# A change to a kernel

A Trainium2 kernel in raw Bass. Each change is traced through the code before it is run; then its result is given, and at the end why.

## The inputs

From the reference program:

~~~python
D_MODEL = 1024
BATCH = 1
SEQ = 256
DEPTH = 2
A_HEADS = 16
A_KV_HEADS = 4
A_HEAD_DIM = 64
A_REP = A_HEADS // A_KV_HEADS
IDX_HEADS = 8
IDX_DIM = 64
IDX_TOPK_MAX = 256
Q_BLOCK = 128
A_Q = A_HEADS * A_HEAD_DIM
A_KV = A_KV_HEADS * A_HEAD_DIM
A_IN = A_Q + 2 * A_KV + IDX_HEADS * IDX_DIM + IDX_DIM + IDX_HEADS
A_SPLITS = (A_Q, A_Q + A_KV, A_Q + 2 * A_KV, A_Q + 2 * A_KV + IDX_HEADS * IDX_DIM,
            A_Q + 2 * A_KV + IDX_HEADS * IDX_DIM + IDX_DIM)
B_HEADS = 4
B_DK = D_MODEL // 2 // B_HEADS
B_DV = D_MODEL // B_HEADS
B_GATE_RANK = 16
B_GATE_TAU = 16.0
B_CHUNK = 64
B_QK = B_HEADS * B_DK
B_V = B_HEADS * B_DV
B_IN = 2 * B_QK + 2 * B_V + B_GATE_RANK
B_SPLITS = (B_QK, 2 * B_QK, 2 * B_QK + B_V, 2 * B_QK + 2 * B_V)
D_FF = 4 * D_MODEL
ROPE_THETA = 500000.0
ROT_DIM = A_HEAD_DIM // 4
LN_EPS = 1e-5
RMS_EPS = 1e-6
DN_ALPHA = (2 * DEPTH) ** 0.25
DN_BETA = (8 * DEPTH) ** -0.25
N_A_LAYERS = (DEPTH + 1) // 2
N_B_LAYERS = DEPTH // 2
DEPTH_2 = 1
def setup_inputs(seed=0):
    out = dict(first_inputs(seed))
    for name, value in second_inputs(seed + 1).items():
        if name != "x":
            out[name + "_2"] = value
    return out
def setup_inputs(seed=0):
    import zlib
    import numpy as np
    out = dict(_drawn_inputs(seed))
    spreads = {}
    factors = {'b_b_a': 4.426,
     'b_g_norm': 8.0,
     'b_fgt_2': 32.856,
     'lam_q1_2': 4.431,
     'lam_k1_2': 3.186,
     'lam_k2_2': 2.822,
     'diff_norm_2': 2.768,
     'b_glu_2': 7.302,
     'conv_dw_b_2': 3.971,
     'conv_ln_g_2': 2.797,
     'conv_ln_b_2': 8.0,
     'b_gate_2': 8.0,
     'ffn_dw_b_2': 3.892}
    for name, (base, spread) in spreads.items():
        noise = np.random.default_rng([zlib.crc32(name.encode()), seed]).standard_normal(out[name].shape)
        drawn = base * np.exp(spread * noise) if base else spread * noise
        out[name] = __import__('jax').numpy.asarray(drawn.astype(out[name].dtype))
    for name, factor in factors.items():
        out[name] = (out[name] * factor).astype(out[name].dtype)
    return out
~~~

## The kernel

This version passes the check below. Parts that the changes do not touch are left out, as marked.

~~~python
import numpy as np
import concourse.bass as bass
from concourse import mybir
from concourse.alu_op_type import AluOpType as ALU
from contextlib import ExitStack
P = 128
S = 256
D = 1024
DB = D // P
RING = 4
UT = 16
UW = UT * P
AHEAD = 3
# ... lines 14 to 20 left out
FB = 22
# ... lines 22 to 30 left out
UNITS = [("iq", 2), ("k", 1), ("v", 1), ("q", 4), ("ao", 4),
# ... lines 32 to 39 left out
COUNT = dict(UNITS)
U0 = {}
NU = 0
for _name, _n in UNITS:
    U0[_name] = NU
# ... lines 45 to 47 left out
def plan():
    job, last, n = {}, {}, [0]
    def add(name, i=0, unit=None, banks=1):
# ... lines 51 to 57 left out
    def norm(name, mean=False):
        if mean:
            add(name + "_mean")
        add(name + "_sq"); add(name + "_rstd")
# ... lines 62 to 116 left out
JOB, LAST = plan()
# ... lines 118 to 156 left out
def build(nc, units_d, x_d, mem_d, pos_d, vec_d, const_d, narrow_a_d, narrow_b_d, narrow_f_d, w_a2_d, b_fgt_d, lam_d, out_d):
# ... lines 158 to 161 left out
    with ctx:
        def sem(name):
            return ctx.enter_context(nc.semaphore(name))
        def sbuf(name, shape, dt=f32, where=ctx):
            return where.enter_context(nc.sbuf_tensor(name, shape, dt))
        raw = [sbuf(f"raw{i}", [P, UW]) for i in range(RING)]
        whi = [sbuf(f"whi{i}", [P, UW], f32r) for i in range(RING)]
        wlo = [sbuf(f"wlo{i}", [P, UW], f32r) for i in range(RING)]
        h = sbuf("h", [P, DB, S])
        z = sbuf("z", [P, DB, S])
        sbuf("ahead_of_x", [P, 16])
        xh = sbuf("xh", [P, DB, S], f32r)
        xl = sbuf("xl", [P, DB, S], f32r)
        sbuf("behind_x", [P, 40])
        consts = sbuf("consts", [P, NC])
        vec = sbuf("vec", [P, NV])
        hvec = sbuf("hvec", [P, 32 + 8 + 1])
# ... lines 179 to 184 stand in the diff
        def vcol(name, i=0):
            return vec[:, COL[name] + i:COL[name] + i + 1]
        ident, ones = const("ident"), const("ones", 0, P)
        lg = [sbuf(f"lg{i}", [P, 2, S]) for i in range(2)]
        pr = [sbuf(f"pr{i}", [P, 2, S]) for i in range(2)]
        pT = [sbuf(f"pT{i}", [P, 4, P]) for i in range(2)]
        nmax = sbuf("nmax", [P, 2, 2])
        rsum = sbuf("rsum", [P, 2, 2])
        rinv = sbuf("rinv", [P, 2])
        squares_of = pr + lg
        shsq = pT[0][0:1, 0:2, :].rearrange("p a s -> p (a s)")
        def stage(*tensors):
            with ExitStack() as own:
                return [sbuf(t[0], t[1], t[2] if len(t) > 2 else f32, own) for t in tensors]
# ... lines 199 to 236 left out
        lin = [ctx.enter_context(nc.psum_tensor(f"lin{i}", [P, 2, S], f32)) for i in range(RING)]
# ... lines 238 to 242 left out
        job_done = sem("job_done")
        evac = [sem(f"evac{i}") for i in range(RING)]
# ... lines 245 to 257 left out
        z_summed, centered, squared, normed = sem("z_summed"), sem("centered"), sem("squared"), sem("normed")
        shifted, near_squared, near_added, shift_squared = sem("shifted"), sem("near_squared"), sem("near_added"), sem("shift_squared")
        paired, scaled, inv_ready = sem("paired"), sem("scaled"), sem("inv_ready")
# ... lines 261 to 272 left out
        def counts(events):
            n, out = 0, {}
            for name, k in events:
                out[name] = n
                n += k
# ... lines 278 to 290 stand in the diff
        SUMMED = {ln: 8 * i for ln, i in LN.items()}
        NEAR = counts([("ln0", 5), ("ln1", 6), ("ln2", 5), ("ln3", 6)])
        ADDED = {ln: 5 * i for ln, i in LN.items()}
        def per(n, g, step):
            return n if g is None else n + g * step
        def low_ready(eng, u, g=None):
            if u in POOL_LOWS:
                eng.wait_ge(pool_lo_ready, u - POOL_LOWS[0] + 1)
            elif u in DMA_LOWS:
# ... lines 300 to 302 left out
        def evacuated(eng, j, g=None):
            eng.wait_ge(evac[j % RING], per(j // RING + 1, g, 1))
        def filled(eng, j, g=None):
            eng.wait_ge(job_done, per(j + 1, g, RING))
# ... lines 307 to 309 left out
            def link(self, ins):
                ins.then_inc(self.sem, 1)
                self.n += 1
                self.eng.wait_ge(self.sem, per(self.n, self.g, self.step))
# ... lines 314 to 322 left out
        UNITS_ATT = [("D", j, t) for j in range(4) for t in range(2)] \
# ... lines 324 to 336 left out
        def att_scores(u, m):
            bank, at = (m, 0) if UNITS_ATT[u][0] == "D" else (u % 2, S * m)
# ... lines 339 to 341 left out
        block = ctx.enter_context(nc.Block())
        @block.sync
        def _(sp):
# ... lines 345 to 362 left out
            for c in range(4):
                sp.wait_ge(normed, NORMED["post_ffn"] + c + 1)
# ... lines 365 to 386 left out
        def _(pe):
            mm = nc.tensor.matmul
            def bank(j, g=None):
                if j >= RING:
                    evacuated(pe, j - RING, g)
                return lin[j % RING]
# ... lines 393 to 400 left out
            def unit_up(u, j, g=None):
# ... lines 402 to 406 left out
                last.then_inc(job_done, 1)
            def unit_first(u, j, event, g=None):
# ... lines 409 to 427 left out
                with_low(3).then_inc(job_done, 1)
            def near_sum(ln):
                pe.wait_ge(z_summed, SUMMED[ln] + 4)
                mm(bank(JOB[ln + "_shift", 0])[:, 0, :], ones, zsum[:], start=True, stop=True).then_inc(job_done, 1)
            def unit_narrow(u, j, ln=None, two_jobs=False):
                arrived(u)
                for m in range(2):
# ... lines 435 to 438 left out
                    if m or two_jobs:
                        last.then_inc(job_done, 1)
# ... lines 441 to 447 left out
            def unit_down(u, j, first, g=None, ln=None):
                arrived(u, g)
                o = bank(j, g)
                for k in range(UT):
                    if ln and k == UT // 2:
                        near_sum(ln)
                    if first is not None and k % 2 == 0:
                        pe.wait_ge(flo, first + k // 2 + 1)
                    last = three(o[:, 0, :], tile(u, k), (fh[:, k, :], fl[:, k, :]), k == 0, k == UT - 1)
                last.then_inc(job_done, 1)
            def unit_tok(u, j):
# ... lines 459 to 464 left out
                last.then_inc(job_done, 1)
            def unit_wide(u, j, a):
                arrived(u)
                for b in range(2):
                    o = bank(j + b)
# ... lines 470 to 472 left out
                    last.then_inc(job_done, 1)
            def ups(name, event=None):
                for i in range(COUNT[name]):
                    if event and i == 0:
                        unit_first(U0[name], JOB[name, 0], event)
                    else:
                        unit_up(U0[name] + i, JOB[name, i])
            def have(event, n=4):
                pe.wait_ge(split_lo, SPLIT[event] + n)
# ... lines 482 to 496 stand in the diff
                    else:
# ... lines 498 to 504 stand in the diff
                for n in range(heads):
                    for t in range(2):
                        col = 2 * (i * heads + n) + t
                        last = mm(o[:, n, t * P:(t + 1) * P], inv[:, col:col + 1].broadcast_to([P, P]), ident, start=True, stop=True)
                last.then_inc(job_done, 1)
            def norm(name, idle=6):
                keep_warm(idle)
                square_sum(name)
                keep_warm(2)
                spread(name)
                keep_warm(11)
            def layer_norm(name):
                keep_warm(5)
                pe.wait_ge(z_summed, SUMMED[name] + DB)
                mm(bank(JOB[name + "_mean", 0])[:, 0, :], ones, zsum[:], start=True, stop=True).then_inc(job_done, 1)
                pe.wait_ge(near_added, ADDED[name] + 5)
                o = bank(JOB[name + "_sq", 0])
                token_sum(o, 0, squares_of[0][:, 0, :], True, False)
                keep_warm(1)
# ... lines 524 to 530 stand in the diff
                keep_warm(8)
            def att_logits(u):
                k, i, t = UNITS_ATT[u]
                if free_after(u, "FX"):
                    pe.wait_ge(neg_ready, free_after(u, "FX"))
                for m in range(2):
                    o = att_scores(u, m)
                    w = att_keys(u, m)
                    q = slice((m if t is None else t) * P, (m if t is None else t) * P + P)
                    if k == "D":
                        r = slice(64 * m, 64 * m + 64)
                        last = mm(o, aqT[r, i, q], akT[r, i, 0:w], start=True, stop=True)
                    else:
                        last = mm(o, xqT[:, i, q], xkT[:, i, :], start=True, stop=True)
                last.then_inc(lg_ready, 1)
            def forget_logits(u):
                pe.wait_ge(neg_ready, u)
                i = UNITS_ATT[u][1]
                for m in range(2):
# ... lines 550 to 554 left out
                    for e in range(2):
                        r, col = slice(64 * e, 64 * e + 8), 64 * e + i + e
# ... lines 557 to 602 left out
            def pair_scores(p):
# ... lines 604 to 606 left out
                for m in range(2):
                    w, q = P * (m + 1), slice(m * P, m * P + P)
                    for e in range(2):
# ... lines 610 to 612 left out
                        if m:
                            last.then_inc(job_done, 1)
# ... lines 615 to 644 left out
            last.then_inc(job_done, 1)
# ... lines 646 to 651 left out
            last.then_inc(job_done, 1)
            def rope(r, raw_jobs, src):
# ... lines 654 to 657 left out
                mm(o[:, 0:n, :], const("perm"), src, start=True, stop=True).then_inc(job_done, 1)
# ... lines 659 to 663 left out
            for i in range(6):
# ... lines 665 to 673 left out
                last.then_inc(job_done, 1)
# ... lines 675 to 716 left out
            pe.wait_ge(normed, NORMED["ln1"] + 4)
# ... lines 718 to 720 left out
            last.then_inc(job_done, 1)
            evacuated(pe, JOB["alow", 0])
            for i in range(2):
# ... lines 724 to 727 left out
                last.then_inc(job_done, 1)
            def level(l):
# ... lines 730 to 738 left out
                last.then_inc(job_done, 1)
            def states():
# ... lines 741 to 744 left out
                for c in range(3):
                    t, r = c // 2, slice(64 * (c % 2), 64 * (c % 2) + 64)
                    for i in range(2):
# ... lines 748 to 751 left out
                        last.then_inc(state_psum if c else job_done, 1)
# ... lines 753 to 782 left out
            for i in range(4):
                if i == 3:
                    pe.wait_ge(kd_ready, 1)
                    for t in range(2):
# ... lines 787 to 789 left out
                        last.then_inc(job_done, 1)
# ... lines 791 to 798 left out
                if l == 2:
                    states()
            in_chunks()
            unit_up(U0["gr"] + 3, JOB["gr", 3])
            o = bank(JOB["gla_sq", 0])
# ... lines 804 to 810 stand in the diff
                spread("gla", i, 2)
            keep_warm(9)
            narrow_units("go", "ln2", "go")
            layer_norm("ln2")
            mlp(1)
            norm("pre_mix")
            ups("aq", "mix")
            pe.wait_ge(mix_loaded, 48)
            o = bank(JOB["fg", 0])
            for k in range(DB):
                last = mm(o[0:8, 0, :], narrow_f[:, k, :], z[:, k, :], start=k == 0, stop=k == DB - 1)
            last.then_inc(job_done, 1)
# ... lines 823 to 839 left out
            att_step(10, ATT0["D"], 16)
            for i in range(1, 4):
                unit_up(U0["gate0"] + i, JOB["gate0", i])
                att_step(10 + i, ATT0["D"], 16)
                if i == 1:
# ... lines 845 to 851 stand in the diff
                    spread("ya", 1, 2)
            def branch(n, b, i):
                if i == 0:
                    pe.wait_ge(b_lo, 2 * n + 2)
                unit_wide(U0[f"br{b}"] + i, JOB[f"br{b}", i], (bhi, blo))
# ... lines 857 to 864 left out
            for i in range(4):
                unit_up(U0["gate1"] + i, JOB["gate1", i])
                if i == 1:
# ... lines 868 to 871 left out
                    last.then_inc(job_done, 1)
# ... lines 873 to 913 left out
            for c in range(2):
                have("xo", c + 1)
                for b in range(2):
                    for m in range(2):
                        for k in (2 * c, 2 * c + 1):
                            last = three(banks[b][:, m, :], tile(U0["xo"], (2 * b + m) * 4 + k), (xh[:, k, :], xl[:, k, :]), m == k == 0, m == 1 and k == 3)
                    if c:
                        last.then_inc(job_done, 1)
            unit_wide(U0["xo"] + 1, JOB["xo", 1], (xh, xl))
            norm("post_x", 0)
            norm("pre_ffn")
            unit_first(U0["fu"], JOB["fu", 0], "ffn")
            unit_up(U0["fu"] + 1, JOB["fu", 1])
            with pe.Fori(0, (FB - 2) // RING) as g:
                for i in range(2, 2 + RING):
                    unit_up(U0["fu"] + i, JOB["fu", i], g)
            for n in range(DB * FB):
                i, k = divmod(n, FB)
                if n % UT == 0:
                    arrived(U0["fd"] + n // UT)
                if k == 0:
                    o = bank(JOB["fd", i])
                if i == 0:
                    pe.wait_ge(ff_lo, k + 1)
# ... lines 938 to 944 stand in the diff
            chain = Chain(act, act_step)
            eps_ln, eps_rms, one = const("ln_eps"), const("rms_eps"), const("one")
            def two(t, c):
                return t[:, 2 * c:2 * c + 2, :]
            def high_part(u, g=None, used=None):
                if u >= NU:
                    return
                act.wait_ge(raw_full[u % RING], per(16 * (u // RING + 1), g, 16))
                if u >= RING:
                    act.wait_ge(job_done, per(LAST[u - RING] + 1 if used is None else used, g, RING))
                if u in DMA_LOWS:
                    f(wlo[u % RING][:], raw[u % RING][:], ACT.Copy, scale=-1.0).then_inc(negated, 1)
                f(whi[u % RING][:], raw[u % RING][:], ACT.Copy).then_inc(hi_ready, 1)
            def unit(name, i):
                high_part(U0[name] + i + AHEAD)
                filled(act, JOB[name, i])
            def passed(name):
                for i in range(COUNT[name]):
                    high_part(U0[name] + i + AHEAD)
            def copy(name, i, dst, scale=1.0):
                unit(name, i)
                j = JOB[name, i]
                f(dst, lin[j % RING][:], ACT.Copy, scale=scale).then_inc(evac[j % RING], 1)
            def split(event, src, ready, n=4):
                for c in range(n):
                    ready(c)
                    f(two(xh, c), two(src, c), ACT.Copy).then_inc(split_hi, 1)
            def squares(name, src, ready, n=4, bias=None):
                for c in range(n):
                    ready(c)
                    if bias is None:
                        last = f(squares_of[c][:], two(src, c), ACT.Square)
                    else:
                        for m in range(2):
# ... lines 979 to 991 stand in the diff
                return lambda c: act.wait_ge(normed, NORMED[name] + c + 1)
            def is_centered(name, n=4):
                return lambda c: act.wait_ge(centered, CENTERED[name] + c + 1) if c < n - 1 else evacuated(act, JOB[name + "_mean", 0])
            def near_squares(name, ready, blocks):
                ready()
                c, m = blocks[0] // 2, blocks[0] % 2
                f(squares_of[c][:, m:m + len(blocks), :], z[:, blocks[0]:blocks[0] + len(blocks), :], ACT.Square).then_inc(near_squared, 1)
            def is_shifted(name, c):
                return lambda: act.wait_ge(shifted, 4 * LN[name] + 3 + c)
            def layer_norm(name, event, bias):
                j = JOB[name + "_mean", 0]
                filled(act, j)
                f(shsq, lin[j % RING][0:1, 0, :], ACT.Square, scale=D ** -0.5).then_inc(shift_squared, 1)
# ... lines 1005 to 1020 left out
            def att_transposed(u):
# ... lines 1022 to 1025 left out
                f(pT[u % 2][:, 0:n, :], att[2][:, 0:n * P].rearrange("p (n q) -> p n q", q=P), ACT.Copy).then_inc(pT_sb, 1)
            def att_result(u):
# ... lines 1028 to 1032 left out
                f(att_out(u), att[3][:, 0:n * P], ACT.Copy).then_inc(o_done, 2 if k == "F" else 1)
# ... lines 1034 to 1047 left out
            f(iwT[64:72, :], lin[j % RING][64:72, 0, :], ACT.Copy).then_inc(iw_rows, 1)
            for r in (0, 64):
                last = f(ikT[r:r + 64, 0, :], lin[j % RING][0:64, 0, :], ACT.Copy)
            last.then_inc(evac[j % RING], 1)
# ... lines 1052 to 1060 left out
            f(iw[:], lin[j % RING][:, :, 0:8], ACT.Copy, scale=8 ** -0.5).then_inc(evac[j % RING], 1)
            copy("k", 0, kT[:])
            for i in range(6):
# ... lines 1064 to 1069 left out
                f(rbuf[i % 2][:], lin[j % RING][:].rearrange("p a s -> p (a s)"), ACT.Relu, scale=64 ** -0.5).then_inc(evac[j % RING], 1)
            act.wait_ge(roped, 4)
            f(kswap[0:64, :, :], kT[64:128, :, :], ACT.Copy).then_inc(kswapped, 1)
            f(kswap[64:128, :, :], kT[0:64, :, :], ACT.Copy).then_inc(kswapped, 1)
# ... lines 1074 to 1084 left out
            def pair_transposed(p):
# ... lines 1086 to 1088 left out
                f(apT[2 * (p % 2)][:, 0:3, :], att[0][:, 0:3 * P].rearrange("p (n q) -> p n q", q=P), ACT.Copy).then_inc(a_pT_sb[0], 1)
            def pair_result(p):
                act.wait_ge(a_pv_psum, p + 1)
                f(qT[:, p, :], att[2 + p % 2][:, 0:S], ACT.Copy).then_inc(a_done, 1)
# ... lines 1093 to 1113 left out
            def mlp(layer):
                for half in range(2):
                    up, dn = f"up{layer}{half}", f"dn{layer}{half}"
                    base = 8 * (2 * layer + half)
                    with act.Fori(0, 2) as g:
                        for i in range(RING):
# ... lines 1120 to 1122 left out
                            f(relu[i % 2][:], lin[j % RING][:], ACT.Relu).then_inc(evac[j % RING], 1)
                            act.wait_ge(sqr_done, per(base + i + 1, g, RING))
                            f(fh[:, bass.ds(g * 8 + 2 * i, 2), :], sqr[i % 2][:], ACT.Copy).then_inc(fhi, 1)
# ... lines 1126 to 1149 left out
            f(alow[:], lin[j % RING][0:16, 0, :], ACT.Copy).then_inc(evac[j % RING], 1)
# ... lines 1151 to 1161 left out
            for i in range(2):
                f(two(decay, i), two(decay, i), ACT.Ln, bias=one).then_inc(softplus, 1)
            def gla_fill(name, i):
                unit(name, i)
                f(two(rgate, i), lin[JOB[name, i] % RING][:], ACT.Tanh, scale=0.5).then_inc(gr_tanh, 1)
# ... lines 1167 to 1169 left out
            for i in range(4):
# ... lines 1171 to 1176 left out
                elif i == 2:
                    for t in range(2):
                        j = JOB["kd", t]
                        filled(act, j)
                        f(pr[t][:].rearrange("p a s -> p (a s)"), lin[j % RING][:].rearrange("p a s -> p (a s)"), ACT.Copy).then_inc(evac[j % RING], 1)
            for l in range(6):
                if l < 5:
                    level_decay(l + 1)
                if l == 2:
                    for i in range(2):
                        j = JOB["state", i]
                        filled(act, j)
                        f(state0[i], lin[j % RING][:], ACT.Copy).then_inc(evac[j % RING], 1)
# ... lines 1190 to 1193 left out
            for i in range(2):
                for half in range(2):
                    act.wait_ge(gla_out, 2 * i + half + 1)
                    f(qk[:, 4 * i:4 * i + 4, :].rearrange("p b (t c s) -> p b t c s", t=2, c=2)[:, :, :, half, :],
                      att[2 * half + i][:].rearrange("p (b t s) -> p b t s", t=2, s=64), ACT.Copy).then_inc(gla_read, 1)
            for hd in range(4):
                act.wait_ge(gla_read, 2 if hd < 2 else 4)
                f(two(z, hd), two(qk, hd), ACT.Square).then_inc(gla_squared, 1)
# ... lines 1202 to 1218 left out
            f(fc[0:8, :], fc[0:8, :], ACT.Ln, bias=one[0:8, :]).then_inc(fg_soft, 1)
# ... lines 1220 to 1230 left out
            def branch_split(n, src, ready):
                for c in range(2):
                    ready(c)
                    f(two(bhi, c), two(src, c), ACT.Copy).then_inc(b_hi, 1)
            def gates(b, i):
                unit(f"gate{b}", i)
                j = JOB[f"gate{b}", i]
                for m in range(2):
                    col = b * 8 + 2 * i + m
                    last = f(gate[:, 2 * i + m, :], lin[j % RING][:, m, :], ACT.Tanh, scale=0.5, bias=hvec[:, col:col + 1])
                last.then_inc(evac[j % RING], 1)
            for s in range(10):
                if s < 4:
                    unit("c", s)
                    j = JOB["c", s]
                    if s % 2 == 0:
# ... lines 1247 to 1250 left out
                        last.then_inc(evac[j % RING], 1)
                else:
# ... lines 1253 to 1255 left out
                    if i % 3 == 0:
                        if i:
                            evacuated(act, JOB["s", i - 2])
                        f(mtmp[1][:], lin[j % RING][:], ACT.Copy).then_inc(evac[j % RING], 1)
                    elif i % 3 == 2:
                        f(two(sgate, i // 3), lin[j % RING][:], ACT.Copy).then_inc(evac[j % RING], 1)
# ... lines 1262 to 1265 left out
            for i in range(2):
                f(two(z, i), two(aqT, i), ACT.Square).then_inc(ya_squared, 1)
# ... lines 1268 to 1310 left out
            for i in range(4):
# ... lines 1312 to 1314 left out
                if i == 0:
                    squares("mem", memT, lambda c: act.wait_ge(mem_loaded, 16))
            split("mem", memT, is_scaled("mem"))
            squares("post_mix", z, lambda c: evacuated(act, JOB["out", c]))
            copy("xk", 0, two(xkT, 0))
            deviation("post_mix", D, eps_rms)
            copy("xk", 1, two(xkT, 1))
            copy("xv", 0, xv_tok[:, :, 0:S])
            squares("pre_x", h, is_normed("post_mix"))
            deviation("pre_x", D, eps_rms)
            copy("xv", 1, xv_tok[:, :, S:2 * S])
            split("xq", z, is_scaled("pre_x"))
            copy("xq", 0, two(xqT, 0))
            att_step(0, ATT0["X"], 4)
            copy("xq", 1, two(xqT, 1))
# ... lines 1330 to 1342 stand in the diff
            split("ffn", z, is_scaled("pre_ffn"))
            for s in range(FB + 2):
                if s < FB:
                    u = s
                    unit("fu", u)
# ... lines 1348 to 1350 left out
                    f(fpad[u % 2][:, :, 2:], lin[j % RING][:], ACT.Copy).then_inc(evac[j % RING], 1)
                    evacuated(act, j)
                    for m in range(2):
                        b = FB * m + u
                        last = f(fconv[:, u % 2, m, :], fpad[u % 2][:, m, 0:S], ACT.Identity, scale=vcol("ffn_dw_2", b), bias=vcol("ffn_dw_b_2", b))
                    last.then_inc(ff_tap, 1)
                if 1 <= s < FB + 1:
                    u = s - 1
                    act.wait_ge(ff_conv, u + 1)
                    f(fth[:, u % 2, :], fconv[:, u % 2, 0, :], ACT.Tanh, scale=0.5).then_inc(ff_tanh, 1)
                if s >= 2:
                    u = s - 2
                    act.wait_ge(ff_y, u + 1)
# ... lines 1364 to 1370 stand in the diff
            v = nc.vector
            chain = Chain(dve, dve_step)
            link = chain.link
            def two(t, c):
                return t[:, 2 * c:2 * c + 2, :]
            def over(row, n=2):
                return row[:, None, :].broadcast_to([P, n, S])
            def psum(j, g=None):
                filled(dve, j, g)
                return lin[j % RING]
            def read_out(ins, j):
                ins.then_inc(evac[j % RING], 1)
            def low_part(u, g=None):
                if u < NU and u not in DMA_LOWS:
# ... lines 1385 to 1392 left out
            def inverse(name, n=2):
                for c in PAIRS.get(name, ()):
                    dve.wait_ge(squared, SQUARED[name] + c + 1)
# ... lines 1396 to 1399 left out
            def center(name, t, width, n=4):
                j = JOB[name + "_mean", 0]
                p = psum(j)
                for c in range(n):
                    ins = v.scalar_tensor_tensor(out=two(t, c), in0=over(p[:, 0, :]), scalar=-1.0 / width, in1=two(t, c), op0=ALU.mult, op1=ALU.add)
# ... lines 1405 to 1411 left out
            def scale(name, c, src, dst, g_name, i=0):
                j = JOB[name + "_rstd", 0]
                p = psum(j)
                for m in (2 * c, 2 * c + 1):
                    ins = v.scalar_tensor_tensor(out=dst[:, m, :], in0=src[:, m, :], scalar=vcol(g_name, i + m), in1=p[:, 0, :], op0=ALU.mult, op1=ALU.mult)
                if c < 3:
                    ins.then_inc(scaled, 1)
                else:
                    read_out(ins, j)
            def layer_norm(name, layer, event, g_name, b_name):
                def bias(m):
                    return vcol(b_name, DB * layer + m)
                def low_biased(c):
                    dve.wait_ge(split_hi, SPLIT[event] + c + 1)
                    for m in (2 * c, 2 * c + 1):
                        ins = v.scalar_tensor_tensor(out=xl[:, m, :], in0=z[:, m, :], scalar=bias(m), in1=xh[:, m, :].bitcast(f32), op0=ALU.add, op1=ALU.subtract)
# ... lines 1428 to 1431 left out
                for c in range(4):
                    ins = v.scalar_tensor_tensor(out=two(z, c), in0=over(p[:, 0, :]), scalar=-1.0 / D, in1=two(z, c), op0=ALU.mult, op1=ALU.add)
# ... lines 1434 to 1446 left out
                dve.wait_ge(scaled, SCALED[name] + 3)
                evacuated(dve, JOB[name + "_rstd", 0])
                for m in range(DB):
                    ins = v.tensor_scalar(h[:, m, :], z[:, m, :], bias(m), None, ALU.add)
                    if m % 2:
                        ins.then_inc(normed, 1)
                link(v.memset(zsum[:], 0.0))
                dve.wait_ge(normed, NORMED[name] + 4)
# ... lines 1455 to 1457 left out
                    scale(name, c, src, dst, g_name)
                    if c:
                        low(event, dst, c - 1)
                low(event, dst, 3)
            def rms_residual(name, g_name):
# ... lines 1463 to 1477 stand in the diff
                dve.wait_ge(z_summed, n)
            def near_shift(ln, src, alpha):
                j = JOB[ln + "_shift", 0]
                p = psum(j)
                for n, c in enumerate((2, 3, 0, 1)):
                    v.scalar_tensor_tensor(out=two(z, c), in0=over(p[:, 0, :]), scalar=-2.0 / D / (alpha if c >= 2 else 1.0),
                                           in1=two(src if c >= 2 else z, c), op0=ALU.mult, op1=ALU.add).then_inc(shifted, 1)
                read_out(v.scalar_tensor_tensor(out=zsum[:], in0=p[:, 0, :], scalar=-8.0 / D, in1=zsum[:], op0=ALU.mult, op1=ALU.add), j)
                evacuated(dve, j)
                dve.wait_ge(shifted, 4 * LN[ln] + 4)
            def add_squares(ln, n, squares, a, b):
                dve.wait_ge(near_squared, NEAR[ln] + squares)
# ... lines 1490 to 1584 left out
            for i in range(6):
# ... lines 1586 to 1588 left out
                for n, hd in enumerate(heads):
                    first = i in (0, 2) and n == 0
                    ins = v.scalar_tensor_tensor(out=work[:, t, 0:w], in0=rbuf[i % 2][:, n * w:(n + 1) * w], scalar=iw[:, t, hd:hd + 1],
# ... lines 1592 to 1723 left out
            def level_pairs(l):
# ... lines 1725 to 1730 left out
                for side, src in ((0, gkT), (1, gqT)):
                    part = [t.rearrange("p a (n two w) -> p (a n) two w", two=2, w=half)[:, :, side, :] for t in (qk[:, 4 * (l % 2):4 * (l % 2) + 4, :], src[:], decay[:])]
                    ins = v.tensor_tensor(part[0], part[1], part[2], ALU.mult)
# ... lines 1734 to 1758 left out
            def carry(c):
                for i in range(2):
# ... lines 1761 to 1765 left out
                    for n in range(2):
                        hd = 2 * i + n
                        ins = v.scalar_tensor_tensor(out=state_of(c, hd), in0=state_of(c - 1, hd), scalar=b_exp[:, hd, c * 64 + 63:c * 64 + 64],
# ... lines 1769 to 1788 left out
            def gated(hd):
                dve.wait_ge(gla_read, 2 * (hd // 2) + 2)
                for dv in range(2):
                    m = 2 * hd + dv
                    ins = v.scalar_tensor_tensor(out=rgate[:, m, :], in0=rgate[:, m, :], scalar=vcol("b_g_norm", dv), in1=qk[:, m, :], op0=ALU.mult, op1=ALU.mult)
# ... lines 1794 to 1802 left out
            for hd in range(4):
                j = JOB["gla_rstd", hd // 2]
                p = psum(j)
                if hd % 2:
                    ins = v.scalar_tensor_tensor(out=two(qk, hd), in0=two(rgate, hd), scalar=0.5, in1=over(p[:, 1, :]), op0=ALU.mult, op1=ALU.mult)
                    read_out(ins, j)
                else:
                    ins = v.scalar_tensor_tensor(out=two(qk, hd), in0=two(rgate, hd), scalar=0.5, in1=over(p[:, 0, :]), op0=ALU.mult, op1=ALU.mult)
# ... lines 1811 to 1839 left out
            def conv_taps(n0, n1):
                for n in range(n0, min(n1, 4 * CONV_K)):
# ... lines 1842 to 1847 left out
                    else:
                        ins = v.scalar_tensor_tensor(out=conv[:, b, :], in0=x, scalar=w, in1=conv[:, b, :], op0=ALU.mult, op1=ALU.add)
# ... lines 1850 to 1867 left out
            def branch_sum(n, b, i, event=None):
                for c in (2 * i, 2 * i + 1):
# ... lines 1870 to 1875 left out
                    else:
                        ins = v.scalar_tensor_tensor(out=two(z, c), in0=t[:], scalar=0.5, in1=two(z, c), op0=ALU.mult, op1=ALU.add)
# ... lines 1878 to 1882 left out
            for s in range(10):
                next_low(*(("c", s) if s < 4 else ("s", s - 4)))
                if s < 4 and s % 2:
# ... lines 1886 to 1889 left out
                    for m in range(2):
                        b = s - 1 + m
                        ins = v.scalar_tensor_tensor(out=upad[:, b, CPAD:], in0=p[:, m, :], scalar=vcol("b_glu_2", b), in1=mtmp[0][:, m, :], op0=ALU.add, op1=ALU.mult)
# ... lines 1893 to 1908 left out
            for i in range(1, 4):
# ... lines 1910 to 1913 left out
                elif i == 3:
                    for c in range(2):
                        j = JOB["ya_rstd", c]
                        p = psum(j)
                        for n in range(2):
                            hd = 2 * c + n
                            ins = v.scalar_tensor_tensor(out=aqT[:, hd, :], in0=aqT[:, hd, :], scalar=hvec[:, 40:41], in1=p[:, n, :], op0=ALU.mult, op1=ALU.mult)
# ... lines 1921 to 1949 left out
            for b in range(4):
                ins = v.scalar_tensor_tensor(out=conv[:, b, :], in0=conv[:, b, :], scalar=vcol("conv_ln_g_2", b), in1=p[:, 0, :], op0=ALU.mult, op1=ALU.mult)
# ... lines 1952 to 2003 left out
            for s in range(FB + 2):
                if s < FB:
# ... lines 2006 to 2008 left out
                    for m in range(2):
                        x, acc, b = fpad[u % 2][:, m, :], fconv[:, u % 2, m, :], FB * m + u
                        link(v.scalar_tensor_tensor(out=acc, in0=x[:, 1:1 + S], scalar=vcol("ffn_dw_2", 2 * FB + b), in1=acc, op0=ALU.mult, op1=ALU.add))
                        ins = v.scalar_tensor_tensor(out=acc, in0=x[:, 2:2 + S], scalar=vcol("ffn_dw_2", 4 * FB + b), in1=acc, op0=ALU.mult, op1=ALU.add)
# ... lines 2013 to 2015 left out
                if 1 <= s < FB + 1:
# ... lines 2017 to 2026 left out
            low_part(U0["fd"] + AHEAD)
            for i in range(DB):
                j = JOB["fd", i]
                for u in range(U0["fd"] + RING, NU):
# ... lines 2031 to 2037 stand in the diff
    for pair in blocks:
        cols = np.concatenate([np.arange(c, c + P) for c in pair])
        kb = w.shape[0] // P
        out.append(w[:, cols].reshape(kb, P, len(pair), P).transpose(1, 2, 0, 3).reshape(P, -1))
# ... lines 2042 to 2044 left out
def tiles_tok(w, start, n):
    return [w[:, start + i * S:start + (i + 1) * S].reshape(DB, P, S).transpose(1, 0, 2).reshape(P, -1) for i in range(n)]
# ... lines 2047 to 2074 left out
    g["xo"] = tiles_wide(i["w_xo_2"][0])
    g["fu"] = tiles_up(up, [(P * b, P * (FB + b)) for b in range(FB)])
    g["fd"] = np.split(np.concatenate(tiles_down(dn), 1), COUNT["fd"], 1)
# ... lines 2078 to 2107 left out
~~~

## The check

Each version is built for the chip and then run in the instruction-level simulator with its race detector on. The run must end, and the outputs must be finite and agree with the reference within bounds. A version can fail by a data race, a semaphore race, a deadlock, NaN or inf, wrong values, a read of memory that it has not written, or a refusal by the build. The simulator fills memory that was never written with NaN and refuses most reads of bytes that still belong to an earlier tile.

## Change 1, to the kernel above

~~~diff
--- before.py
+++ after.py
@@ -179,6 +179,7 @@
         zsum = sbuf("zsum", [P, S])
         dev = sbuf("dev", [P, 8])
         inv = sbuf("inv", [P, 8])
+        sqrt_ahead = sbuf("sqrt_ahead", [P, 1])
         def const(name, a=0, b=None):
             n = dict(CONSTS)[name]
             return consts[:, CC[name] + a:CC[name] + (n if b is None else b)]
@@ -278,13 +279,13 @@
             return out
         SPLIT = counts([(e, 4) for e in ("x", "ao", "mlp0", "gla", "go", "mlp1", "mix", "out", "mem", "xq")] + [("xo", 2), ("ffn", 4)])
         NORMED = counts([("ln0", 4), ("ln1", 4), ("ln2", 4), ("ln3", 4), ("post_mix", 4), ("post_x", 4), ("post_ffn", 4)])
-        SCALED = counts([(e, 3) for e in ("ln0", "ln1", "ln2", "ln3", "pre_mix", "mem", "pre_x", "pre_ffn")])
+        SCALED = counts([(e, 3) for e in ("ln0", "ln1", "ln2", "ln3", "pre_mix", "mem", "post_mix", "pre_x", "post_x", "pre_ffn", "post_ffn")])
         CENTERED = counts([("conv", 1)])
         LN = {"ln0": 0, "ln1": 1, "ln2": 2, "ln3": 3}
         SQUARED = counts([("pre_mix", 4), ("conv", 2), ("mem", 4),
                           ("post_mix", 4), ("pre_x", 4), ("post_x", 4), ("pre_ffn", 4), ("post_ffn", 4)])
         PAIRS = {"conv": (0, 1), "mem": range(4), "post_mix": range(4),
-                 "post_x": range(4), "post_ffn": range(4)}
+                 }
         PAIRED = counts([(e, len(p)) for e, p in PAIRS.items()])
         INV = counts([(e, 1) for e in ("ln0", "ln1", "gla", "ln2", "ln3", "pre_mix", "ya", "conv", "mem", "post_mix", "pre_x",
                                        "post_x", "pre_ffn", "post_ffn")])
@@ -482,15 +483,16 @@
             def keep_warm(n):
                 for _ in range(n):
                     mm(att[0][:, 0:P], ident, ident, start=True, stop=True)
-            def token_sum(o, col, block, first, last, width=P):
+            def token_sum(o, col, block, first, last, width=8):
                 flat = o[:].rearrange("p a s -> p (a s)")
                 for t in range(2):
                     ins = mm(flat[:, (col + t) * width:(col + t + 1) * width], block[:, t * P:(t + 1) * P], ones[:, 0:width],
                              start=first and t == 0, stop=last and t == 1)
                 return ins
-            def square_sum(name, blocks=DB):
-                o = bank(JOB[name + "_sq", 0])
-                for c in range(blocks // 2):
+            def square_sum(name, blocks=DB, chunks=None):
+                chunks = range(blocks // 2) if chunks is None else chunks
+                o = bank(JOB[name + "_sq", 0]) if 0 in chunks else lin[JOB[name + "_sq", 0] % RING]
+                for c in chunks:
                     added = c in PAIRS.get(name, ())
                     if added:
                         pe.wait_ge(paired, PAIRED[name] + PAIRS[name].index(c) + 1)
@@ -498,7 +500,8 @@
                         pe.wait_ge(squared, SQUARED[name] + c + 1)
                     for n in range(1 if added else 2):
                         last = token_sum(o, 0, squares_of[c][:, n, :], c == n == 0, c == blocks // 2 - 1 and (added or n == 1))
-                last.then_inc(job_done, 1)
+                if blocks // 2 - 1 in chunks:
+                    last.then_inc(job_done, 1)
             def spread(name, i=0, heads=1):
                 pe.wait_ge(inv_ready, INV[name] + 1)
                 o = bank(JOB[name + "_rstd", i])
@@ -524,7 +527,7 @@
                 pe.wait_ge(shift_squared, LN[name] + 1)
                 flat = o[:].rearrange("p a s -> p (a s)")
                 for t in range(2):
-                    last = mm(flat[:, t * P:t * P + 8], shsq[:, t * P:(t + 1) * P], const("neg")[0:1, :], start=False, stop=t == 1)
+                    last = mm(flat[:, t * 8:t * 8 + 8], shsq[:, t * P:(t + 1) * P], const("neg")[0:1, :], start=False, stop=t == 1)
                 last.then_inc(job_done, 1)
                 keep_warm(2)
                 spread(name)
@@ -804,7 +807,7 @@
             for hd in range(4):
                 pe.wait_ge(gla_squared, hd + 1)
                 for b in range(2):
-                    last = token_sum(o, 2 * hd, z[:, 2 * hd + b, :], hd == b == 0, hd == 3 and b == 1, 64)
+                    last = token_sum(o, 2 * hd, z[:, 2 * hd + b, :], hd == b == 0, hd == 3 and b == 1)
             last.then_inc(job_done, 1)
             keep_warm(3)
             for i in range(2):
@@ -845,7 +848,7 @@
                     pe.wait_ge(ya_squared, 2)
                     o = bank(JOB["ya_sq", 0])
                     for hd in range(4):
-                        last = token_sum(o, 2 * hd, z[:, hd, :], hd == 0, hd == 3, 64)
+                        last = token_sum(o, 2 * hd, z[:, hd, :], hd == 0, hd == 3)
                     last.then_inc(job_done, 1)
                 elif i == 2:
                     spread("ya", 0, 2)
@@ -938,7 +941,12 @@
                 last = three(o[:, 0, :], tile(U0["fd"] + n // UT, n % UT), (gh[:, k, :], gl[:, k, :]), k == 0, k == FB - 1)
                 if k == FB - 1:
                     last.then_inc(job_done, 1)
-            norm("post_ffn", 0)
+                if k == FB // 2 and i in (3, 5, 7):
+                    square_sum("post_ffn", chunks=[(i - 3) // 2])
+            square_sum("post_ffn", chunks=[3])
+            keep_warm(2)
+            spread("post_ffn")
+            keep_warm(11)
         @block.scalar
         def _(act):
             f = nc.scalar.activation
@@ -979,13 +987,14 @@
                             last = f(squares_of[c][:, m, :], src[:, 2 * c + m, :], ACT.Square, bias=bias(2 * c + m))
                     last.then_inc(squared, 1)
             def deviation(name, over, eps, n=2):
-                width = P if n == 2 else 64
                 j = JOB[name + "_sq", 0]
                 filled(act, j)
                 if INV[name]:
                     act.wait_ge(inv_ready, INV[name])
-                sums = lin[j % RING][:].rearrange("p a s -> p (a s)")[:, 0:n * width].rearrange("p (n w) -> p n w", w=width)[:, :, 0]
+                sums = lin[j % RING][:].rearrange("p a s -> p (a s)")[:, 0:n * 8].rearrange("p (n w) -> p n w", w=8)[:, :, 0]
                 f(dev[:, 0:n], sums, ACT.Sqrt, scale=1.0 / over, bias=eps).then_inc(evac[j % RING], 1)
+            def load_sqrt():
+                f(sqrt_ahead[:], const("one"), ACT.Sqrt)
             def is_scaled(name):
                 return lambda c: act.wait_ge(scaled, SCALED[name] + c + 1) if c < 3 else evacuated(act, JOB[name + "_rstd", 0])
             def is_normed(name):
@@ -1330,13 +1339,15 @@
             for s in range(1, 4 + 3):
                 att_step(s, ATT0["X"], 4)
             split("xo", xqT, lambda c: act.wait_ge(o_done, ATT0["X"] + 2 * c + 2), 2)
-            passed("xo")
+            high_part(U0["xo"] + AHEAD)
             for c in range(4):
                 j = JOB["xo", 0] + c
+                if c == 2:
+                    high_part(U0["xo"] + 1 + AHEAD)
+                    load_sqrt()
                 filled(act, j)
+                f(squares_of[c][:], lin[j % RING][:], ACT.Square).then_inc(squared, 1)
                 f(two(z, c), lin[j % RING][:], ACT.Copy).then_inc(evac[j % RING], 1)
-                evacuated(act, j)
-                f(squares_of[c][:], two(z, c), ACT.Square).then_inc(squared, 1)
             deviation("post_x", D, eps_rms)
             squares("pre_ffn", h, is_normed("post_x"))
             deviation("pre_ffn", D, eps_rms)
@@ -1364,7 +1375,14 @@
                     f(gh[:, u, :], fy[:, u % 2, :], ACT.Copy).then_inc(ff_hi, 1)
             for i in range(COUNT["fd"]):
                 high_part(U0["fd"] + i + AHEAD)
-            squares("post_ffn", z, lambda c: evacuated(act, JOB["fd", 2 * c + 1]))
+            load_sqrt()
+            for i in range(DB):
+                j = JOB["fd", i]
+                filled(act, j)
+                last = f(squares_of[i // 2][:, i % 2, :], lin[j % RING][:, 0, :], ACT.Square)
+                if i % 2:
+                    last.then_inc(squared, 1)
+                f(z[:, i, :], lin[j % RING][:, 0, :], ACT.Copy).then_inc(evac[j % RING], 1)
             deviation("post_ffn", D, eps_rms)
         @block.vector
         def _(dve):
@@ -1463,15 +1481,20 @@
                 inverse(name)
                 j = JOB[name + "_rstd", 0]
                 p = psum(j)
+                def add_pair(c):
+                    dve.wait_ge(scaled, SCALED[name] + c + 1)
+                    v.tensor_tensor(two(h, c), two(h, c), two(z, c), ALU.add).then_inc(normed, 1)
                 for c in range(4):
                     for m in (2 * c, 2 * c + 1):
                         ins = v.scalar_tensor_tensor(out=z[:, m, :], in0=z[:, m, :], scalar=vcol(g_name, m), in1=p[:, 0, :], op0=ALU.mult, op1=ALU.mult)
-                        if m == DB - 1:
-                            read_out(ins, j)
-                            evacuated(dve, j)
-                        elif m % 2:
-                            link(ins)
-                    v.tensor_tensor(two(h, c), two(h, c), two(z, c), ALU.add).then_inc(normed, 1)
+                    if c < 3:
+                        ins.then_inc(scaled, 1)
+                    else:
+                        read_out(ins, j)
+                    if c:
+                        add_pair(c - 1)
+                evacuated(dve, j)
+                v.tensor_tensor(two(h, 3), two(h, 3), two(z, 3), ALU.add).then_inc(normed, 1)
                 dve.wait_ge(normed, NORMED[name] + 4)
             def add_up(m, n):
                 v.tensor_tensor(zsum[:, None, :], zsum[:, None, :], z[:, m:m + 1, :], ALU.add).then_inc(z_summed, 1)
@@ -2031,7 +2054,6 @@
                     if LAST[u - RING] == j:
                         filled(dve, j)
                         low_part(u)
-                read_out(v.tensor_copy(z[:, i, :], psum(j)[:, 0, :]), j)
             rms_residual("post_ffn", "norm_ffn_post_2")
 def tiles_up(w, blocks):
     out = []
~~~

### Trace

1. Hunks in order.
- 179: new SBUF tensor `sqrt_ahead`, [P, 1] fp32.
- 278: `SCALED` gains post_mix, post_x and post_ffn, 3 each; `PAIRS` loses post_x and post_ffn.
- 482/498: `token_sum` default width goes from P to 8; `square_sum` takes `chunks`, with `bank()` called only when chunk 0 is included and `job_done` raised only with the last chunk.
- 524: the shift correction writes at `t * 8`.
- 804, 845: gla and ya sums use width 8 instead of 64.
- 938: post_ffn sums are placed inside the fd loop at `k == FB // 2` for i = 3, 5, 7, and chunk 3 after it.
- 979: `deviation` reads at stride 8; `load_sqrt` is added.
- 1330: xo evacuation: the second `high_part` moves to c == 2, and Square reads PSUM directly.
- 1364: ScalarE evacuates the fd jobs and squares them.
- 1463: `rms_residual` uses `scaled` instead of `link`, with adds one pair behind.
- 2031: the VectorE fd copy is removed.

2. `sqrt_ahead` adds 4 bytes per partition, a small growth. Its input is `const("one")`, which existing code passes as a [P, 1] bias, so the shapes agree. It is written twice by ScalarE and never read. The two writes lie at xo c = 2 and after the FFN, with `inv_ready` and `filled` waits fed by other engines between them. Closed.

3. Does width 8 keep the columns aligned? For n = 2, `token_sum` writes columns 0:8 and 8:16; `deviation` views `0:16` as (2, 8) and takes columns 0 and 8. The correction matmul writes `t * 8 : t * 8 + 8`, the same columns, with start=False. For gla and ya, `(2*hd + t) * 8` gives 0, 8, ..., 56, and `0:n*8` with n = 8 reads those. Only the first matmul has start=True. The PSUM page of the Trainium skill says that this clears the bits of the whole bank, so each later column group overwrites on first touch and then accumulates. Closed by `.rearrange("p (n w) -> p n w", w=8)[:, :, 0]`.

4. `SCALED`: the offsets become pre_mix 12, mem 15, post_mix 18, pre_x 21, post_x 24, pre_ffn 27, post_ffn 30. `rms_residual` raises `scaled` at c = 0, 1, 2, three times per call, matching. `add_pair(0)` comes in trip c = 1 and waits for offset + 1, raised in trip 0. In trip 3, `add_pair(2)` waits for offset + 3, raised in trip 2. The last pair waits through `evacuated(dve, j)` after `read_out`. No self-wait lacks its increment.

5. `PAIRS`: `inverse` loops over `PAIRS.get(name, ())`, now empty for post_x and post_ffn. `PAIRED` keeps conv 0, mem 2, post_mix 6; the removed entries were last, so nothing shifts. `square_sum` then waits on `squared` and sums both blocks of each chunk. Closed by `for n in range(1 if added else 2)`.

6. xo evacuation. For c = 0, `filled`, then Square reads the bank and Copy reads it and raises `evac`. Both reads are on the ScalarE queue, which is strict FIFO by the skill's PSUM page, and the increment is on the second. VectorE reads z only after post_x's rstd job, which follows `deviation`, a later ScalarE instruction than the c = 3 Copy.
The moved `high_part(U0["xo"] + 1 + AHEAD)` is for unit xo+4 and needs xo's first unit finished, job X+1 (X being the first xo job). By trip c = 2 ScalarE has already passed `filled` for X+1. Units xo and xo+1 had their high parts made earlier, so PE does not need this one for X+2 and X+3. No cycle.

7. fd jobs. Call them F to F+7. Which number has `post_ffn_sq`? `filled` waits for `job_done >= j + 1`, and `job_done` rises once per job in PE order. In the passing version PE closes F to F+7 and only then the square sum, and `deviation` must wait for that sum. The plan is not touched by any hunk. Hence `JOB["post_ffn_sq", 0]` is F+8, with rstd F+9. The body of `plan` is partly left out, but the printed waits fix the order.

8. Running PE through the loop.
- i = 0, k = 0: `bank(F)`, needing F-4 evacuated.
- i = 1, 2: likewise banks F+1 and F+2. Each closes at k = 21.
- i = 3, k = 0: `bank(F+3)`, needing F-1 evacuated; available.
- i = 3, k = 11 (`FB // 2` = 11), n = 77: `square_sum("post_ffn", chunks=[0])`. Since `0 in chunks`, it calls `bank(JOB["post_ffn_sq", 0])` = `bank(F+8)`.
Inside `bank`, `if j >= RING: evacuated(pe, j - RING, g)` waits for job F+4: `evac[(F+4) % 4] >= (F+4)//4 + 1`.

9. Can that count be there already? The semaphore `evac[F % 4]` rises once per job of that bank. After F is evacuated it stands at F//4 + 1. The wait needs F//4 + 2, which only the evacuation of F+4 gives. The new ScalarE loop raises it with the Copy at i = 4, after `filled(act, F+4)`, needing `job_done >= F + 5`. PE has raised `job_done` only to F+3, because F+3 closes at k = 21 of the current i = 3 and F+4 opens at i = 4. PE stands at k = 11 of i = 3 and issues its queue in order.

10. Does any other engine break the cycle? VectorE no longer raises `evac` for fd jobs; that line was removed. ScalarE stops at i = 3 in `filled(act, F+3)`. VectorE's low parts with `LAST[u - RING] == j` stop at the same kind of wait. Nothing else printed raises that semaphore for F+4. The cycle is PE waits for ScalarE's evacuation of F+4, ScalarE waits for PE's job F+3. It holds on every schedule.

11. The rest of the tail. The `squared` counts fit: one increment per odd i, four in all, and chunk c waits for `SQUARED + c + 1`. Chunk 0 at i = 3 needs the squares of F and F+1, both closed by then, so that wait would pass. Chunks 1 and 2 take `lin[...]` without a bank wait and are never reached. The bank number also shows the placement as wrong in itself: F+8 shares lin[F % 4] with F+4, whose accumulation is due at i = 4 while the square sum would be open.

12. Weighing. The width, `SCALED`, `PAIRS`, xo and residual changes close on printed lines. The early `bank(F+8)` at n = 77 is certain and is met before any output of post_ffn. The forecast is a deadlock in the fd loop.

Verdict before the run: it deadlocks (chance of passing: 3 in 100).

### Result

The version deadlocked.

~~~text
DeadlockException: Deadlock detected!
simulate(): machine quiescent with 6 timeline(s) still parked — deadlock:
  Core 0: PE waits for ACT, ACT waits for PE.
  The program has branches, so an instruction said to be still to come may never run.
  Core 0: PE is stuck at I-8916 (EventSemaphore, just before kernel.py:489): evac0 (Sem113) is 67 and must be >= 69. ACT I-11126 (Activation, kernel.py:1385) would add 1, but comes 8 instructions after I-11116, where ACT is stuck; 2 more instructions would add to it.
  Core 0: ACT is stuck at I-11116 (Activation, kernel.py:965): job_done (Sem112) is 271 and must be >= 272. PE I-8951 (Matmult, kernel.py:397) would add 1, but comes 34 instructions after I-8916, where PE is stuck; 6 more instructions would add to it.
  Core 0: SP is stuck at I-421 (DMACopy, kernel.py:366): normed (Sem154) is 24 and must be >= 25. DVE I-14025 (TensorTensor, kernel.py:1486) would add 1, but comes 11 instructions after I-14009, where DVE is stuck; 3 more instructions would add to it.
  Core 0: DVE is stuck at I-14009 (EventSemaphore, just before kernel.py:1404): job_done (Sem112) is 271 and must be >= 272. PE I-8951 (Matmult, kernel.py:397) would add 1, but comes 34 instructions after I-8916, where PE is stuck; 6 more instructions would add to it.
  Core 0: PL is stuck at I-14051 (EventSemaphore, just after kernel.py:386): barrier_Pool_Activation_PE_DVE_SP_gather (Sem96) is 0 and must be >= 4. ACT I-14042 (Drain, just after kernel.py:995) would add 1, but comes 26 instructions after I-11116, where ACT is stuck; 3 more instructions would add to it.
~~~

## Trying a fix

Step 9 has the PE half. Closing F+3 makes `job_done` 272, so F is 268; `bank(F+8)` at i = 3 needs F+4 evacuated, `evac0` 69. But `evac0` is 67, where F's evacuation would make it 68. ScalarE therefore stands earlier than step 9 says: at line 965, the `whi` copy of `high_part`, for unit fd+8, whose slot frees with unit fd+4 (n = 64 to 79, job F+3). The change left all high parts before ScalarE's new evacuations. Even without the early sum, fd+9 needs F+4 closed, and PE's `bank(F+4)` needs F evacuated. A repair that keeps ScalarE's new evacuations must interleave high parts with evacuations, as VectorE does with `LAST[u - RING] == j`, and open F+8 after F+4 closes. At i = 5 the shared bank is free; F+5 to F+7 use the others.

~~~diff
--- before.py
+++ after.py
@@ -942,6 +942,6 @@
                 if k == FB - 1:
                     last.then_inc(job_done, 1)
-                if k == FB // 2 and i in (3, 5, 7):
-                    square_sum("post_ffn", chunks=[(i - 3) // 2])
+                if k == FB // 2 and i in (5, 7):
+                    square_sum("post_ffn", chunks=[0, 1] if i == 5 else [2])
             square_sum("post_ffn", chunks=[3])
             keep_warm(2)
@@ -1374,10 +1374,12 @@
                     act.wait_ge(ff_y, u + 1)
                     f(gh[:, u, :], fy[:, u % 2, :], ACT.Copy).then_inc(ff_hi, 1)
-            for i in range(COUNT["fd"]):
-                high_part(U0["fd"] + i + AHEAD)
+            high_part(U0["fd"] + AHEAD)
             load_sqrt()
             for i in range(DB):
                 j = JOB["fd", i]
                 filled(act, j)
+                for u in range(U0["fd"] + RING, NU):
+                    if LAST[u - RING] == j:
+                        high_part(u)
                 last = f(squares_of[i // 2][:, i % 2, :], lin[j % RING][:, 0, :], ACT.Square)
                 if i % 2:
~~~

At i = 5 PE needs only F+4 evacuated and the squares of F to F+3, all from closed jobs. ScalarE makes fd+4 to fd+10 in trips 0, 1, 2, 2, 3, 4, 5, before PE reaches each, and evacuates F before PE opens F+4. The sum stays open in a bank that F+5 to F+7 leave alone. The remaining risk is a fault in the left-out low parts or loads, or a race in the tail that the deadlock hid. Chance of passing: 88 in 100.

The patched version passed the check.

The run bears out both moves together; neither was run alone, and the patched version was not run on a chip. The patch cures the cycle. It gives up the sum placed at i = 3: chunk 0 now joins chunk 1 at i = 5, and the high parts follow fd jobs. "earlier than step 9 says" names the wrong step: step 10 puts ScalarE at `filled(act, F+3)`.

## Why change 1 failed

The rule is the code's own in-order semaphore waits: an engine that stands at a wait issues nothing behind it in its queue. An evacuation that the producer needs must therefore not stand behind a wait for a job that the producer closes only after it.

Before the change VectorE evacuated each fd job in the same loop as its low parts, so ScalarE's prefetch loop could stand ahead without holding a bank, and the square sum came after the last fd job. By the code both moves are needed (not run): with only the high parts moved, ScalarE stops at `filled` for F+3. A chip would hang too: the Trainium skill's hang page lists an unsatisfiable set of semaphore waits as a cause.

The trace in hindsight. Steps 8 and 9 decided it and hold: `bank(F+8)` at n = 77 asks for F+4. The prefetch loop, the other half of the cycle, was missed, although it is printed.

Step 10 is false: "ScalarE stops at i = 3 in `filled(act, F+3)`". It never reached its fd evacuation loop. Step 11 is false: "so that wait would pass". The squares of F and F+1 follow the stuck loop, so chunk 0's `squared` wait could not be met there. The result settles the F+8 numbering that step 7 inferred around left-out `plan` lines.

To carry over. When PSUM evacuation moves to another engine, walk that engine's whole queue up to each evacuation, including prefetch loops that wait on the producer's later jobs. When a bank is claimed earlier, check that its previous job is already closed at that point of the claiming queue, and that its evacuation waits for nothing that stands behind the claim.
